# A change to a kernel

A Trainium2 kernel in Tile. Each change is traced through the code before it is run; then its result is given, and at the end why.

## The inputs

From the reference program:

~~~python
D_MODEL = 2048
BATCH = 1
SEQ = 256
DEPTH = 1
D_MIX = D_MODEL
D_FOX = D_MIX // 2
D_HGRN = D_MIX - D_FOX
FOX_HEADS = 8
FOX_HEAD_DIM = D_FOX // FOX_HEADS
HGRN_EXPAND = 128
HGRN_HEADS = D_HGRN // HGRN_EXPAND
HGRN_DV = D_HGRN // HGRN_HEADS
D_FF = 5632
CONV_WIDTH = 3
PLE_DIM = 256
Q_BLOCK = 128
CHUNK = 64
EPS = 1e-6
OFF_FOX_K = D_FOX
OFF_FOX_V = 2 * D_FOX
OFF_FOX_F = 3 * D_FOX
OFF_HG_Q = OFF_FOX_F + FOX_HEADS
OFF_HG_F = OFF_HG_Q + D_HGRN
OFF_HG_I = OFF_HG_F + D_HGRN
OFF_HG_G = OFF_HG_I + D_HGRN
N_IN = OFF_HG_G + D_HGRN
N_MIXERS = 2
GRID_W = 64
NA_HEADS = 16
NA_HEAD_DIM = D_MODEL // NA_HEADS
WIN_H = 8
WIN_W = 16
ML_PROJ_FACTOR = 2
ML_INNER = ML_PROJ_FACTOR * D_MODEL
ML_HEADS = 4
ML_HEAD_DIM = ML_INNER // ML_HEADS
ML_QKV_BLOCK = 4
ML_CONV_K = 4
ML_CHUNK = 64
MLP_HIDDEN = 4 * D_MODEL
RMS_EPS = 1e-6
LN_EPS = 1e-5
_drawn_inputs = setup_inputs
def setup_inputs(seed=0):
    out = dict(first_inputs(seed))
    for name, value in second_inputs(seed + 1).items():
        if name != "x":
            out[name + "_2"] = value
    return out
def setup_inputs(seed=0):
    import zlib
    import numpy as np
    out = dict(_drawn_inputs(seed))
    spreads = {}
    factors = {'g_mix_pre': 3.326,
     'g_hgrn_out': 8.0,
     'g_mix_post': 7.411,
     'g_ffn_pre': 7.154,
     'conv_b': 7.525,
     'g_ffn_post': 8.0,
     'g_ple_in': 8.0,
     'g_ple_post': 8.0,
     'norm_mix_2': 8.0,
     'norm_mlp_2': 13.58,
     'na_q_gain_2': 8.0,
     'na_k_gain_2': 8.0,
     'na_rel_bias_2': 5.902}
    for name, (base, spread) in spreads.items():
        noise = np.random.default_rng([zlib.crc32(name.encode()), seed]).standard_normal(out[name].shape)
        drawn = base * np.exp(spread * noise) if base else spread * noise
        out[name] = __import__('jax').numpy.asarray(drawn.astype(out[name].dtype))
    for name, factor in factors.items():
        out[name] = (out[name] * factor).astype(out[name].dtype)
    return out
~~~

## The kernel

This version passes the check below. Parts that the changes do not touch are left out, as marked.

~~~python
import math
from contextlib import ExitStack
import concourse.bass as bass
import concourse.tile as tile
from concourse import mybir
from concourse._compat import with_exitstack
F32 = mybir.dt.float32
F32R = mybir.dt.float32r
U8 = mybir.dt.uint8
AF = mybir.ActivationFunctionType
ALU = mybir.AluOpType
AX = mybir.AxisListType.X
P = 128
T = 256
D = 2048
KD = D // P
DF = 5632
HID = 8192
N_IN = 7176
# ... lines 20 to 25 stand in the diff
C_QG = C_CB + 88
C_KG = C_QG + 1
C_BF = C_KG + 1
# ... lines 29 to 35 stand in the diff
    nc = tc.nc
    PSUM = bass.MemoryType.PSUM
    cp = ctx.enter_context(tc.tile_pool(name="cp", bufs=1))
    sp = ctx.enter_context(tc.tile_pool(name="sp", bufs=4))
# ... lines 40 to 74 stand in the diff
            t = xp.tile([P, 4, 512], F32R, name="xt")
            out_.append(t)
        return out_
    def xk(tiles, k):
        return tiles[k // 4][:, k % 4, :]
    def put(dst, a, n, src):
# ... lines 81 to 187 stand in the diff
            fg = s1.tile([P, H * T], F32, name="fg")
            q = s1.tile([P, H * T], F32, name="q")
            kk = s1.tile([P, H * T], F32, name="kk")
            cu = s1.tile([P, H * T], F32, name="cu")
# ... lines 192 to 199 stand in the diff
            nc.scalar.activation(t1, t1, AF.Ln, bias=1.0)
            nc.vector.scalar_tensor_tensor(kk, fg, 0.0, t1, ALU.max, ALU.add)
# ... lines 202 to 213 stand in the diff
                    ps = aux.tile([P, 512], F32, name="ps")
                    for j in range(2):
                        o = (2 * hp + j) * T
                        for b in range(2):
                            sl = slice(o + b * P, o + (b + 1) * P)
                            nc.tensor.matmul(ps[:, j * T + b * P:j * T + (b + 1) * P], lhs[:, sl], rhs[:, sl], start=True, stop=True)
                    m = lv[:, li * P:(li + 1) * P]
                    for b, so in ((0, 0), (1, 256)):
                        nc.vector.copy_predicated(S[:, 2 * hp:2 * hp + 2, so:so + P], m.unsqueeze(1).to_broadcast([P, 2, P]),
                                                  ps.rearrange("p (j b t) -> p j b t", j=2, b=2)[:, :, b, :])
            end = blk(cu)[:, :, 63:64]
            E = s1.tile([P, H * T], F32, name="E", bufs=2)
            nc.vector.tensor_sub(blk(E), end.to_broadcast([P, 4 * H, 64]), blk(cu))
# ... lines 227 to 229 left out
            E2 = s1.tile([P, H * T], F32, name="E", bufs=2)
# ... lines 231 to 237 left out
            ps = aux.tile([P, 512], F32, name="ps")
# ... lines 239 to 241 left out
            for li in range(1, 7):
# ... lines 243 to 246 left out
                if b > 1:
                    E = s1.tile([P, H * T], F32, name="E", bufs=2)
# ... lines 249 to 254 left out
                else:
                    E = s1.tile([P, H * T], F32, name="E", bufs=2)
                    nc.scalar.activation(seg(E)[:, :, 1, :], seg(gl)[:, :, 1, :], AF.Exp)
                    nc.scalar.copy(seg(QK)[:, :, 0, :], seg(kk)[:, :, 0, :])
                    nc.vector.tensor_mul(seg(QK)[:, :, 1, :], seg(q)[:, :, 1, :], seg(E)[:, :, 1, :])
                products(QK, QK, li)
            products(kk, q, 7)
            for tt in range(2):
                po = aux.tile([P, 512], F32, name="ps")
                for h in range(H):
                    o, hs = po[:, h * P:(h + 1) * P], slice(h * P, (h + 1) * P)
                    if tt == 0:
                        nc.tensor.matmul(o, S[:, h, 0:P], iv[:, 0, hs], start=True, stop=True)
                    else:
                        nc.tensor.matmul(o, S[:, h, P:2 * P], iv[:, 0, hs], start=True, stop=False)
# ... lines 270 to 276 stand in the diff
                nc.vector.tensor_mul(y3(y), y3(po), r[:, :H].unsqueeze(2).to_broadcast([P, H, P]))
                nc.vector.tensor_mul(y3(y), y3(y), vc[:, C_GH:C_GH + P].unsqueeze(1).to_broadcast([P, H, P]))
                nc.vector.tensor_mul(y, y, sg[:, tt, :])
                pt = aux.tile([P, 512], F32, name="ps")
                for h in range(H):
                    nc.tensor.transpose(pt[:, h * P:(h + 1) * P], y[:, h * P:(h + 1) * P], ident)
                hi = AT[2 + g][:, :, tt * P:(tt + 1) * P]
                nc.scalar.copy(hi, y3(pt))
                nc.vector.tensor_sub(AT[2 + g][:, :, T + tt * P:T + (tt + 1) * P], y3(pt), hi.bitcast(F32))
        vf = s1.tile([P, 2, 1032], F32, name="vf")
        ls = s1.tile([P, 2, 8], F32, name="ls")
        cq = s1.tile([P, 2, 8], F32, name="cq")
# ... lines 289 to 295 stand in the diff
            nc.scalar.activation(t, f, AF.Abs)
            nc.scalar.activation(t, t, AF.Exp, scale=-1.0)
            nc.scalar.activation(t, t, AF.Ln, bias=1.0)
            nc.vector.scalar_tensor_tensor(ls, f, 0.0, t, ALU.min, ALU.subtract)
            ps = aux.tile([P, 512], F32, name="ps")
            nc.tensor.matmul(ps[:, :8], tri, ls[:, 0, :], start=True, stop=True)
            nc.tensor.matmul(ps[:, 8:16], ones, ls[:, 0, :], start=True, stop=False)
            nc.tensor.matmul(ps[:, 8:16], tri, ls[:, 1, :], start=False, stop=True)
            nc.vector.tensor_copy(cq.rearrange("p h n -> p (h n)"), ps[:, :16])
            ps = aux.tile([P, 512], F32, name="ps")
            nc.tensor.matmul(ps[:8, :P], ls[:, 0, :], tri, start=True, stop=True)
            nc.tensor.matmul(ps[:8, P:T], ls[:, 0, :], ones, start=True, stop=False)
            nc.tensor.matmul(ps[:8, P:T], ls[:, 1, :], tri, start=False, stop=True)
            nc.vector.tensor_scalar_mul(cT, ps[:8, :T], -1.0)
# ... lines 310 to 317 stand in the diff
                t = s1.tile([P, 384], F32, name="pr", bufs=2)
                mx = sp.tile([P, 2], F32, name="mx")
                sm = sp.tile([P, 2], F32, name="sm")
                ps = aux.tile([P, 512], F32, name="ps")
                for qt, n, a in ((0, P, 0), (1, T, P)):
                    o = ps[:, a:a + n]
# ... lines 324 to 326 left out
                    nc.vector.scalar_tensor_tensor(s, o, cq[:, qt, hd:hd + 1], cs[:, K_MSK + T - n:K_MSK + T], ALU.add, ALU.add)
                    nc.vector.reduce_max(mx[:, qt:qt + 1], s, axis=AX, negate=True)
                    nc.scalar.activation(s, s, AF.Exp, bias=mx[:, qt:qt + 1], accum_out=sm[:, qt:qt + 1])
# ... lines 330 to 332 left out
                pt = aux.tile([P, 512], F32, name="ps")
                for b in range(3):
                    nc.tensor.transpose(pt[:, b * P:(b + 1) * P], t[:, b * P:(b + 1) * P], ident)
                pT = s1.tile([P, 384], F32, name="pT", bufs=2)
                nc.scalar.copy(pT, pt[:, :384])
                po = aux.tile([P, 512], F32, name="ps")
                hs = slice(hd * P, (hd + 1) * P)
                nc.tensor.matmul(po[:, :P], vf[:, 0, hs], pT[:, :P], start=True, stop=True)
                nc.tensor.matmul(po[:, P:T], vf[:, 0, hs], pT[:, P:T], start=True, stop=False)
                nc.tensor.matmul(po[:, P:T], vf[:, 1, hs], pT[:, T:], start=False, stop=True)
                put(xk(AT, hd), 0, T, po[:, :T])
        hgrn(0)
        hgrn(1)
        fox_vf()
        for hp in range(4):
# ... lines 348 to 477 stand in the diff
                tk = s3.tile([P, 2, 512], F32, name="tk", bufs=1)
                def evac(h, ps, tk=tk):
                    sh = sp.tile([P, 8], F32, name="ss")
                    for a in range(4):
                        j = s3.tile([P, P], F32, name="junk")
                        nc.scalar.activation(j, ps[:, a * P:(a + 1) * P], AF.Square, scale=rs[h][:, :1], accum_out=sh[:, a:a + 1])
                    r = rstd_of(sh[:, :4], 4, 1.0 / P)
# ... lines 485 to 491 stand in the diff
                        for h in range(2):
                            hd = 2 * ap_ + a
                            nc.tensor.transpose(pt[:, a * T + h * P:a * T + (h + 1) * P], tk[:, h, hd * P:(hd + 1) * P], ident)
                    nc.scalar.mul(hT[:, 2 * ap_:2 * ap_ + 2, :].rearrange("p a t -> p (a t)"), pt, vc[:, gcol:gcol + 1])
                qk.append(hT)
            for a in range(4):
                hd = 4 * ch + a
                bt = s3.tile([P, 512], F32, name="bt")
                nc.sync.dma_start(bt, na_bias[hd])
                ps = aux.tile([P, 512], F32, name="ps")
# ... lines 502 to 508 left out
                for qt in range(2):
                    nc.scalar.activation(t[:, qt, :], t[:, qt, :], AF.Exp, bias=mx[:, qt:qt + 1], accum_out=sm[:, qt:qt + 1])
# ... lines 511 to 513 left out
                pt = aux.tile([P, 512], F32, name="ps")
                for kt in range(2):
                    for qt in range(2):
                        nc.tensor.transpose(pt[:, kt * T + qt * P:kt * T + (qt + 1) * P], t[:, qt, kt * P:(kt + 1) * P], ident)
                pT = s3.tile([P, 512], F32, name="pT")
                nc.scalar.copy(pT, pt)
                po = aux.tile([P, 512], F32, name="ps")
                for kt in range(2):
# ... lines 522 to 570 stand in the diff
    i = np.arange(P)
    c[:, K_ID:K_ID + P] = np.eye(P)
# ... lines 573 to 579 stand in the diff
        m[:, n] = (s == t) if b == 0 else (s // (2 * b) == t // (2 * b)) & (s % (2 * b) < b) & (t % (2 * b) >= b)
    return c, m.reshape(P, -1)
def _arrays(inputs):
    import numpy as np
    g = {k: np.asarray(v) for k, v in inputs.items()}
    col = lambda a: a.reshape(-1, P).T
    vec = np.zeros((P, N_VEC), np.float32)
    for c, n in ((C_GIN, "g_mix_pre"), (C_GFFN, "g_ffn_pre"), (C_GPLE, "g_ple_in"), (C_GNA, "norm_mix_2"), (C_GMLP, "norm_mlp_2")):
        vec[:, c:c + KD] = col(g[n][0])
    for j in range(3):
        vec[:, C_CW + j * 88:C_CW + (j + 1) * 88] = col(g["conv_w"][0, j])
    vec[:, C_CB:C_CB + 88] = col(g["conv_b"][0])
    vec[:, C_QG] = g["na_q_gain_2"][0]
    vec[:, C_KG] = g["na_k_gain_2"][0]
    vec[:, C_BF:C_BF + 8] = g["b_fox_f"][0][None, :]
    vec[:, C_GH:C_GH + P] = g["g_hgrn_out"][0][None, :]
    rel = g["na_rel_bias_2"][0]
    t = np.arange(T)
    r, c = t // 64, t % 64
    start = np.clip(c - 8, 0, 48)
    dr = r[None, :] - r[:, None] + 7
    dc = c[None, :] - c[:, None]
    inside = (c[None, :] >= start[:, None]) & (c[None, :] < start[:, None] + 16)
# ... lines 603 to 615 stand in the diff
    from concourse.bass_utils import run_bass_kernel_spmd
    nc = bacc.Bacc("TRN2", target_bir_lowering=False, num_devices=1)
    arrays, args = {}, []
    for name, a in _arrays(inputs).items():
        a = np.ascontiguousarray(a)
        arrays[f"in_{name}"] = a
        args.append(nc.dram_tensor(f"in_{name}", a.shape, mybir.dt.from_np(a.dtype), kind="ExternalInput").ap())
    args.append(nc.dram_tensor("out_h", (T, D), F32, kind="ExternalOutput").ap())
# ... lines 624 to 626 left out
    return r.results[0]["out_h"].reshape(1, T, D)
~~~

## The check

Each version is built for the chip and then run in the instruction-level simulator with its race detector on. The run must end, and the outputs must be finite and agree with the reference within bounds. A version can fail by a data race, a semaphore race, a deadlock, NaN or inf, wrong values, a read of memory that it has not written, or a refusal by the build. The simulator fills memory that was never written with NaN and refuses most reads of bytes that still belong to an earlier tile. Tile gives a tile its slot at its first write; tiles of one tag take their slots in the order in which the code first writes them, while other ready work may be reordered; a deadlock over slots is found when the kernel is built.

## Change 1, to the kernel above

~~~diff
--- before.py
+++ after.py
@@ -20,6 +20,7 @@
 EPS = 1e-6
 NEG = -1e30
 LEVELS = (64, 32, 16, 8, 4, 2, 1, 0)
+H4 = 4 * T
 C_GIN, C_GFFN, C_GPLE, C_GNA, C_GMLP = 0, 16, 32, 48, 64
 C_CW = 80
 C_CB = C_CW + 3 * 88
@@ -29,7 +30,38 @@
 C_GH = C_BF + 8
 N_VEC = C_GH + 128
 K_ID, K_TRI, K_ONE, K_MSK, K_RST = 0, 128, 256, 384, 640
-N_CST = K_RST + 512
+N_CST = K_RST + T
+FFN_PHASES = ((0, 12), (12, 12), (24, 12), (36, 8))
+MLP_PHASES = ((0, 12), (12, 12), (24, 12), (36, 12), (48, 12), (60, 4))
+def _groups():
+    kd = list(range(KD))
+    chunks = [[(c * 512, 512)] for c in range(4)]
+    g = {}
+    a = []
+    for i in range(2):
+        a += [([(5128 + i * 512, 512)], kd), ([(6152 + i * 512, 512)], kd)]
+        a += [([(c + i * 512 + d * T, T)], kd) for c in (4104, 3080) for d in range(2)]
+    a += [([(2048 + c * 344, 344)], kd) for c in range(3)]
+    for i in range(4):
+        a += [([(i * T, T)], kd), ([(1024 + i * T, T)], kd)]
+    g["w_in"] = a
+    g["w_out"] = [(c, list(range(8, 16)) + list(range(8))) for c in chunks]
+    a = [([(0, T), (DF, T)], kd)]
+    for f in range(2, DF // P, 2):
+        a += [([(f * P, T)], kd), ([(DF + f * P, T)], kd)]
+    g["w_up"] = a
+    g["w_down"] = [(c, list(range(f, f + n))) for f, n in FFN_PHASES for c in chunks]
+    g["w_gate"] = [(c, kd) for c in chunks]
+    g["w_proj"] = [(c, [0, 1]) for c in chunks]
+    g["w_qkv"] = [([(w * D + c * 512, 512)], kd) for c in range(4) for w in (2, 0, 1)]
+    g["w_o"] = [(c, kd) for c in chunks]
+    g["w1"] = [([(0, 512)], kd)] + [([(f * P, T)], kd) for f in range(4, HID // P, 2)]
+    g["w2"] = [(c, list(range(f, f + n))) for f, n in MLP_PHASES for c in chunks]
+    return g
+def _blocks(cols, ks):
+    cn = sum(n for _, n in cols)
+    per = 2048 // cn
+    return [(a, min(per, len(ks) - a)) for a in range(0, len(ks), per)], cn
 @with_exitstack
 def kernel_body(ctx: ExitStack, tc: tile.TileContext, x, p_t, w_in, w_out, g_mix_post, w_up, w_down,
                            g_ffn_post, w_gate, w_proj, g_ple_post, w_qkv, w_o, w1, w2, na_bias, vec, cst, lvl, out, stop=99):
@@ -40,35 +72,48 @@
     xp = ctx.enter_context(tc.tile_pool(name="xp", bufs=8))
     rawp = ctx.enter_context(tc.tile_pool(name="rawp", bufs=2))
     wp = ctx.enter_context(tc.tile_pool(name="wp", bufs=6))
-    mm = ctx.enter_context(tc.tile_pool(name="mm", bufs=5, space=PSUM))
-    aux = ctx.enter_context(tc.tile_pool(name="aux", bufs=3, space=PSUM))
+    mm = ctx.enter_context(tc.tile_pool(name="mm", bufs=2, space=PSUM))
+    aux = ctx.enter_context(tc.tile_pool(name="aux", bufs=4, space=PSUM))
     cs = cp.tile([P, N_CST], F32, name="cs")
     vc = cp.tile([P, N_VEC], F32, name="vc")
     lv = cp.tile([P, len(LEVELS) * P], U8, name="lv")
     eps = cp.tile([P, 1], F32, name="eps")
-    nc.sync.dma_start(cs[:, :K_TRI], cst[:, :K_TRI])
-    nc.sync.dma_start(vc, vec)
+    nc.scalar.dma_start(cs[:, :K_TRI], cst[:, :K_TRI])
+    nc.scalar.dma_start(vc[:, :C_CW], vec[:, :C_CW])
     nc.gpsimd.memset(eps, EPS)
     ident = cs[:, K_ID:K_ID + P]
     def high():
         return tc.high_priority(offset=4000)
-    def weights(w, k0, kn, c0, cn):
-        per, sub = 2048 // cn, 1024 // cn
-        for a in range(0, kn, per):
-            n = min(per, kn - a)
-            raw = rawp.tile([P, per, cn], F32, name="raw")
-            r0 = (k0 + a) * P
-            with high():
-                nc.sync.dma_start(raw[:, :n, :], w[r0:r0 + n * P, c0:c0 + cn].rearrange("(k p) c -> p k c", p=P))
-            for b in range(0, n, sub):
-                m = min(sub, n - b)
-                hi = wp.tile([P, sub, cn], F32R, name="hi")
-                lo = wp.tile([P, sub, cn], F32R, name="lo")
+    srcs = {"w_in": w_in, "w_out": w_out, "w_up": w_up, "w_down": w_down, "w_gate": w_gate, "w_proj": w_proj,
+            "w_qkv": w_qkv, "w_o": w_o, "w1": w1, "w2": w2}
+    todo = {k: list(v) for k, v in _groups().items()}
+    at = dict.fromkeys(srcs, 0)
+    def weights(name, hook=None):
+        cols, ks = todo[name].pop(0)
+        blocks, cn = _blocks(cols, ks)
+        offs = []
+        for _, n in blocks:
+            offs.append(at[name])
+            at[name] += P * n * cn
+        def tiles():
+            sub = 1024 // cn
+            for (_, n), o in zip(blocks, offs):
+                raw = rawp.tile([P, 2048], F32, name="raw")
                 with high():
-                    nc.scalar.copy(hi[:, :m, :], raw[:, b:b + m, :])
-                    nc.vector.tensor_sub(lo[:, :m, :], raw[:, b:b + m, :], hi[:, :m, :].bitcast(F32))
-                for j in range(m):
-                    yield hi[:, j, :], lo[:, j, :]
+                    nc.sync.dma_start(raw[:, :n * cn], srcs[name][o:o + P * n * cn].rearrange("(p f) -> p f", p=P))
+                if hook:
+                    hook.pop(0)()
+                for b in range(0, n, sub):
+                    m = min(sub, n - b)
+                    hi = wp.tile([P, 1024], F32R, name="hi")
+                    lo = wp.tile([P, 1024], F32R, name="lo")
+                    src = raw[:, b * cn:(b + m) * cn]
+                    with high():
+                        nc.scalar.copy(hi[:, :m * cn], src)
+                        nc.vector.tensor_sub(lo[:, :m * cn], src, hi[:, :m * cn].bitcast(F32))
+                    for j in range(m):
+                        yield hi[:, j * cn:(j + 1) * cn], lo[:, j * cn:(j + 1) * cn]
+        return tiles()
     def xtiles(n):
         out_ = []
         for _ in range(n):
@@ -81,107 +126,121 @@
         hi = dst[:, a:a + n]
         nc.scalar.copy(hi, src)
         nc.vector.tensor_sub(dst[:, T + a:T + a + n], src, hi.bitcast(F32))
-    def xform(parts, cn, evac):
-        acc = []
-        for _ in range(2):
-            t = mm.tile([P, 512], F32, name="acc")
-            acc.append(t)
-        n = len(parts)
-        for i, (xt, it) in enumerate(parts):
+    def xform(xs, it, cn, evac, lead=0, pre=None):
+        acc = mm.tile([P, 2, 512], F32, name="acc")
+        n = len(xs)
+        ws = {}
+        for i in range(n + lead):
+            if i < n:
+                if pre:
+                    pre(i)
+                ws[i] = next(it)
+            for h, j in ((0, i), (1, i - lead)):
+                if not 0 <= j < n:
+                    continue
+                wh, wl = ws[j]
+                xh, xl = xs[j][:, h * P:(h + 1) * P], xs[j][:, T + h * P:T + (h + 1) * P]
+                o = acc[:, h, :cn]
+                nc.tensor.matmul(o, xh, wh, start=(j == 0), stop=False)
+                nc.tensor.matmul(o, xh, wl, start=False, stop=False)
+                nc.tensor.matmul(o, xl, wh, start=False, stop=(j == n - 1))
+                if j == n - 1:
+                    evac(h, o)
+    def wform(xs, it, evac):
+        acc = mm.tile([P, 2, 512], F32, name="acc")
+        n = len(xs)
+        for i, x_ in enumerate(xs):
             wh, wl = next(it)
-            for h in range(2):
-                xh, xl = xt[:, h * P:(h + 1) * P], xt[:, T + h * P:T + (h + 1) * P]
-                nc.tensor.matmul(acc[h][:, :cn], xh, wh, start=(i == 0), stop=False)
-                nc.tensor.matmul(acc[h][:, :cn], xh, wl, start=False, stop=False)
-                nc.tensor.matmul(acc[h][:, :cn], xl, wh, start=False, stop=(i == n - 1))
-        for h in range(2):
-            evac(h, acc[h][:, :cn])
-    def wform(parts, nf, evac):
-        acc = []
-        for _ in range(nf):
-            t = mm.tile([P, 512], F32, name="acc")
-            acc.append(t)
-        n = len(parts)
-        for i, (xt, it) in enumerate(parts):
-            wh, wl = next(it)
-            for f in range(nf):
-                fs = slice(f * P, (f + 1) * P)
+            for f in range(2):
+                fs, o = slice(f * P, (f + 1) * P), acc[:, f, :]
                 if i == n - 1:
-                    nc.tensor.matmul(acc[f][:, T:], wl[:, fs], xt[:, :T], start=False, stop=False)
-                    nc.tensor.matmul(acc[f], wh[:, fs], xt, start=(n == 1), stop=True)
+                    nc.tensor.matmul(o[:, T:], wl[:, fs], x_[:, :T], start=False, stop=False)
+                    nc.tensor.matmul(o, wh[:, fs], x_, start=False, stop=True)
                 else:
-                    nc.tensor.matmul(acc[f], wh[:, fs], xt, start=(i == 0), stop=False)
-                    nc.tensor.matmul(acc[f][:, T:], wl[:, fs], xt[:, :T], start=False, stop=False)
-        for f in range(nf):
-            evac(f, acc[f])
-    def parts_of(tiles, ks, it):
-        return [(xk(tiles, k), it) for k in ks]
+                    nc.tensor.matmul(o, wh[:, fs], x_, start=(i == 0), stop=False)
+                    nc.tensor.matmul(o[:, T:], wl[:, fs], x_[:, :T], start=False, stop=False)
+        evac(acc)
+    def ktiles(tiles, ks):
+        return [xk(tiles, k) for k in ks]
+    def add_halves(pool, dst, ps):
+        r = pool.tile([P, 2, T], F32, name="right")
+        nc.scalar.copy(r, ps[:, :, T:])
+        nc.vector.tensor_add(dst, ps[:, :, :T], r)
     def rstd_of(ss, n, scale):
         r = sp.tile([P, 16], F32, name="rstd")
         nc.scalar.activation(r[:, :n], ss, AF.Sqrt, scale=scale, bias=eps)
         nc.vector.reciprocal(r[:, :n], r[:, :n])
         return r
-    def sumsq(junkp, dst, src):
+    def sumsq(junkp, dst, src, name="junk"):
         n = src.shape[-1]
-        j = junkp.tile([P, n], F32, name="junk")
+        j = junkp.tile([P, n], F32, name=name)
         nc.scalar.activation(j, src, AF.Square, accum_out=dst)
     def total(ss4):
         t = sp.tile([P, 1], F32, name="tot")
         nc.vector.reduce_sum(t, ss4, axis=AX)
         return t
-    def diag_of(r):
-        d = sp.tile([P, P], F32, name="diag", bufs=2)
-        nc.vector.tensor_scalar_mul(d, ident, r)
-        return d
-    def transpose_in(src, half, diag, gcol, tiles):
-        for g in range(4):
+    def transpose_in(src, half, c, gcol, tiles):
+        ps = aux.tile([P, 512], F32, name="ps")
+        for j in range(4):
+            nc.tensor.transpose(ps[:, j * P:(j + 1) * P], src[:, c * 512 + j * P:c * 512 + (j + 1) * P], ident)
+        a = half * P
+        for j in range(4):
+            k = 4 * c + j
+            dst = xk(tiles, k)
+            hi, gc = dst[:, a:a + P], vc[:, gcol + k:gcol + k + 1]
+            sj = ps[:, j * P:(j + 1) * P]
+            nc.scalar.mul(hi, sj, gc)
+            nc.vector.scalar_tensor_tensor(dst[:, T + a:T + a + P], sj, gc, hi.bitcast(F32), ALU.mult, ALU.subtract)
+    XT = xtiles(4)
+    tri, ones = cs[:, K_TRI:K_TRI + P], cs[:, K_ONE:K_ONE + P]
+    rx = cp.tile([P, 2], F32, name="rx")
+    rrow = cp.tile([P, T], F32, name="rrow")
+    rrowq = cp.tile([P, T], F32, name="rrowq")
+    xin = []
+    for _ in range(2):
+        t = xp.tile([P, D], F32, name="xt")
+        xin.append(t)
+    def load_x(c):
+        for h in range(2):
+            with high():
+                nc.sync.dma_start(xin[h][:, c * 512:(c + 1) * 512], x[h * P:(h + 1) * P, c * 512:(c + 1) * 512])
+    with tc.tile_pool(name="s1", bufs=1) as s1:
+        def load_rest():
+            lf = s1.tile([P, H4], F32, name="E", bufs=2)
+            nc.sync.dma_start(cs[:, K_TRI:], cst[:, K_TRI:])
+            nc.sync.dma_start(vc[:, C_CW:], vec[:, C_CW:])
+            nc.sync.dma_start(lf, lvl)
+            nc.gpsimd.tensor_copy(lv, lf)
+        def enter(i):
+            if i % 4 == 0:
+                for h in range(2):
+                    transpose_in(xin[h], h, i // 4, C_GIN, XT)
+            if i == KD - 1:
+                x_stats()
+                x_rows()
+        def in_w(evac):
+            wform(ktiles(XT, range(KD)), weights("w_in"), evac)
+        def in_x(cn, evac, **kw):
+            xform(ktiles(XT, range(KD)), weights("w_in", kw.pop("hook", None)), cn, evac, **kw)
+        def x_stats():
+            for h in range(2):
+                ss = sp.tile([P, 8], F32, name="ss")
+                for c in range(4):
+                    sumsq(s1, ss[:, c:c + 1], xin[h][:, c * 512:(c + 1) * 512], "y")
+                r = rstd_of(total(ss[:, :4]), 1, 1.0 / D)
+                nc.vector.tensor_copy(rx[:, h:h + 1], r[:, :1])
+        def x_rows():
             ps = aux.tile([P, 512], F32, name="ps")
-            for j in range(4):
-                k = 4 * g + j
-                o = ps[:, j * P:(j + 1) * P]
-                if diag is None:
-                    nc.tensor.transpose(o, src[:, k * P:(k + 1) * P], ident)
-                else:
-                    nc.tensor.matmul(o, src[:, k * P:(k + 1) * P], diag, start=True, stop=True)
-            for j in range(4):
-                k = 4 * g + j
-                dst = xk(tiles, k)
-                a = half * P
-                hi, gc = dst[:, a:a + P], vc[:, gcol + k:gcol + k + 1]
-                s = ps[:, j * P:(j + 1) * P]
-                nc.scalar.mul(hi, s, gc)
-                nc.vector.scalar_tensor_tensor(dst[:, T + a:T + a + P], s, gc, hi.bitcast(F32), ALU.mult, ALU.subtract)
-    XT = xtiles(4)
-    with tc.tile_pool(name="s0", bufs=1) as s0:
-        x0 = s0.tile([P, 2, D], F32, name="x0")
-        for h in range(2):
-            for c in range(4):
-                nc.sync.dma_start(x0[:, h, c * 512:(c + 1) * 512], x[h * P:(h + 1) * P, c * 512:(c + 1) * 512])
-        nc.sync.dma_start(cs[:, K_TRI:], cst[:, K_TRI:])
-        lf = s0.tile([P, len(LEVELS) * P], F32, name="lf")
-        nc.sync.dma_start(lf, lvl)
-        nc.gpsimd.tensor_copy(lv, lf)
-        for h in range(2):
-            ss = sp.tile([P, 8], F32, name="ss")
-            for c in range(4):
-                sumsq(s0, ss[:, c:c + 1], x0[:, h, c * 512:(c + 1) * 512])
-            r = rstd_of(total(ss[:, :4]), 1, 1.0 / D)
-            transpose_in(x0[:, h, :], h, diag_of(r[:, :1]), C_GIN, XT)
-    AT = xtiles(4)
-    tri, ones = cs[:, K_TRI:K_TRI + P], cs[:, K_ONE:K_ONE + P]
-    with tc.tile_pool(name="s1", bufs=1) as s1:
-        def in_w(c0, nf, evac):
-            wform(parts_of(XT, range(KD), weights(w_in, 0, KD, c0, nf * P)), nf, evac)
-        def in_x(c0, cn, evac):
-            xform(parts_of(XT, range(KD), weights(w_in, 0, KD, c0, cn)), cn, evac)
-        def both(dst, ps, scale=1.0):
-            r = s1.tile([P, T], F32, name="right", bufs=2)
-            if scale == 1.0:
-                nc.scalar.copy(r, ps[:, T:])
-                nc.vector.tensor_add(dst, ps[:, :T], r)
-            else:
-                nc.scalar.mul(r, ps[:, T:], scale)
-                nc.vector.scalar_tensor_tensor(dst, ps[:, :T], scale, r, ALU.mult, ALU.add)
+            for h in range(2):
+                d = s1.tile([P, P], F32, name="y")
+                nc.vector.tensor_scalar_mul(d, ident, rx[:, h:h + 1])
+                nc.tensor.matmul(ps[:, h * P:(h + 1) * P], ones, d, start=True, stop=True)
+            nc.scalar.copy(rrow, ps[:, :T])
+            nc.scalar.mul(rrowq, ps[:, :T], 128 ** -0.5)
+        def both(dst, ps, row_):
+            add_halves(s1, dst, ps)
+            nc.vector.tensor_mul(dst, dst, row_.unsqueeze(1).to_broadcast([P, 2, T]))
+        AT = xtiles(4)
         def hgrn(g):
             H = 4
             blk = lambda t: t.rearrange("p (n b) -> p n b", b=64)
@@ -192,8 +251,16 @@
             iv = s1.tile([P, 2, 512], F32, name="iv")
             sg = s1.tile([P, 2, 512], F32, name="sg")
             S = s1.tile([P, H, 384], F32, name="S")
+            pair = lambda t, d: t[:, 2 * d * T:2 * (d + 1) * T].rearrange("p (f t) -> p f t", f=2)
+            ev_i = lambda h, ps: nc.scalar.mul(iv[:, h, :], ps, rx[:, h:h + 1])
+            if g == 0:
+                load_x(0)
+                in_x(512, ev_i, pre=enter, hook=[lambda: load_x(1), lambda: load_x(2), lambda: load_x(3), load_rest])
+            else:
+                in_x(512, ev_i)
+            in_x(512, lambda h, ps: nc.scalar.activation(sg[:, h, :], ps, AF.Silu, scale=rx[:, h:h + 1]))
             for d in range(2):
-                in_w(4104 + g * 512 + d * T, 2, lambda f, ps, d=d: both(fg[:, (2 * d + f) * T:(2 * d + f + 1) * T], ps))
+                in_w(lambda ps, d=d: both(pair(fg, d), ps, rrow))
             t1 = s1.tile([P, H * T], F32, name="E", bufs=2)
             nc.scalar.activation(t1, fg, AF.Abs)
             nc.scalar.activation(t1, t1, AF.Exp, scale=-1.0)
@@ -202,12 +269,10 @@
             nc.scalar.activation(kk, kk, AF.Exp, scale=-1.0)
             gl = fg
             nc.vector.scalar_tensor_tensor(gl, fg, 0.0, t1, ALU.min, ALU.subtract)
-            for a in range(0, H * T, 512):
-                nc.vector.tensor_tensor_scan(cu[:, a:a + 512], cs[:, K_RST:], gl[:, a:a + 512], 0.0, ALU.mult, ALU.add)
+            for a in range(0, H * T, T):
+                nc.vector.tensor_tensor_scan(cu[:, a:a + T], cs[:, K_RST:], gl[:, a:a + T], 0.0, ALU.mult, ALU.add)
             for d in range(2):
-                in_w(3080 + g * 512 + d * T, 2, lambda f, ps, d=d: both(q[:, (2 * d + f) * T:(2 * d + f + 1) * T], ps))
-            in_x(5128 + g * 512, 512, lambda h, ps: nc.scalar.copy(iv[:, h, :], ps))
-            in_x(6152 + g * 512, 512, lambda h, ps: nc.scalar.activation(sg[:, h, :], ps, AF.Silu))
+                in_w(lambda ps, d=d: both(pair(q, d), ps, rrow))
             nc.gpsimd.memset(S, 0.0)
             def products(lhs, rhs, li):
                 for hp in range(2):
@@ -270,7 +335,7 @@
                         nc.tensor.matmul(o, S[:, h, 2 * P:], iv[:, 1, hs], start=False, stop=True)
                 ss = sp.tile([P, 8], F32, name="ss")
                 for h in range(H):
-                    sumsq(s1, ss[:, h:h + 1], po[:, h * P:(h + 1) * P])
+                    sumsq(s1, ss[:, h:h + 1], po[:, h * P:(h + 1) * P], "y")
                 r = rstd_of(ss[:, :H], H, 1.0 / P)
                 y = s1.tile([P, 512], F32, name="y")
                 y3 = lambda t: t.rearrange("p (h d) -> p h d", h=H)
@@ -289,7 +354,7 @@
         cT = s1.tile([8, T], F32, name="cT")
         def fox_vf():
             for c in range(3):
-                in_x(2048 + c * 344, 344, lambda h, ps, c=c: nc.scalar.copy(vf[:, h, c * 344:(c + 1) * 344], ps))
+                in_x(344, lambda h, ps, c=c: nc.scalar.mul(vf[:, h, c * 344:(c + 1) * 344], ps, rx[:, h:h + 1]))
             f = s1.tile([P, 2, 8], F32, name="f8")
             t = s1.tile([P, 2, 8], F32, name="t8")
             nc.vector.tensor_add(f, vf[:, :, 1024:], vc[:, C_BF:C_BF + 8].unsqueeze(1).to_broadcast([P, 2, 8]))
@@ -310,8 +375,8 @@
         def fox(hp):
             q = s1.tile([P, 2, T], F32, name="qf")
             k = s1.tile([P, 2, T], F32, name="kf")
-            in_w(hp * T, 2, lambda f, ps: both(q[:, f, :], ps, 128 ** -0.5))
-            in_w(1024 + hp * T, 2, lambda f, ps: both(k[:, f, :], ps))
+            in_w(lambda ps: both(q, ps, rrowq))
+            in_w(lambda ps: both(k, ps, rrow))
             for j in range(2):
                 hd = 2 * hp + j
                 sel = ident[:8, hd:hd + 1].to_broadcast([8, P])
@@ -348,130 +413,156 @@
             fox(hp)
     rp = ctx.enter_context(tc.tile_pool(name="rp", bufs=1))
     hh = rp.tile([P, 2, D], F32, name="hh")
-    mixp = ExitStack()
-    mp = mixp.enter_context(tc.tile_pool(name="mp", bufs=1))
-    s2 = mixp.enter_context(tc.tile_pool(name="s2", bufs=2))
+    part = ExitStack()
+    mp = part.enter_context(tc.tile_pool(name="mp", bufs=1))
+    s2 = part.enter_context(tc.tile_pool(name="s2", bufs=2))
     mix = mp.tile([P, 2, D], F32, name="mix")
     for h in range(2):
         nc.sync.dma_start(hh[:, h, :], x[h * P:(h + 1) * P, :])
-    def row(g):
-        t = mp.tile([P, D], F32, name="row")
-        nc.sync.dma_start(t, g.partition_broadcast(P))
+    def row(g, c):
+        t = s2.tile([P, 512], F32, name="row")
+        nc.sync.dma_start(t, g[c * 512:(c + 1) * 512].partition_broadcast(P))
         return t
-    def residual(h, ss, nss=None):
-        r = rstd_of(total(ss[h][:, :4]), 1, 1.0 / D)
-        n = sp.tile([P, 8], F32, name="nss")
-        for c in range(4):
-            s = slice(c * 512, (c + 1) * 512)
-            nc.vector.scalar_tensor_tensor(hh[:, h, s], mix[:, h, s], r[:, :1], hh[:, h, s], ALU.mult, ALU.add)
-            sumsq(rp, n[:, c:c + 1], hh[:, h, s])
-        return n
     def new_ss():
         o = []
         for _ in range(2):
             t = sp.tile([P, 8], F32, name="ss")
             o.append(t)
         return o
-    gr = row(g_mix_post)
+    def cols(c):
+        return slice(c * 512, (c + 1) * 512)
+    def add_mix(h, c, r):
+        nc.vector.scalar_tensor_tensor(hh[:, h, cols(c)], mix[:, h, cols(c)], r[:, :1], hh[:, h, cols(c)], ALU.mult, ALU.add)
+    def to_next(h, ss, gcol, tiles, rs, scaled=False):
+        r = rstd_of(total(ss[h][:, :4]), 1, 1.0 / D)
+        n = sp.tile([P, 8], F32, name="nss")
+        for c in range(4):
+            add_mix(h, c, r)
+            sumsq(rp, n[:, c:c + 1], hh[:, h, cols(c)])
+            if not scaled:
+                transpose_in(hh[:, h, :], h, c, gcol, tiles)
+        r = rstd_of(total(n[:, :4]), 1, 1.0 / D)
+        if scaled:
+            for c in range(4):
+                m = mix[:, h, cols(c)]
+                if c % 2:
+                    nc.scalar.mul(m, hh[:, h, cols(c)], r[:, :1])
+                else:
+                    nc.vector.tensor_scalar_mul(m, hh[:, h, cols(c)], r[:, :1])
+                transpose_in(mix[:, h, :], h, c, gcol, tiles)
+        rs.append(r)
+    LEAD = 6
     ss = new_ss()
-    order = list(range(8, 16)) + list(range(8))
+    XT = xtiles(4)
+    rs = []
     for c in range(4):
-        def evac(h, ps, c=c):
-            s = slice(c * 512, (c + 1) * 512)
+        gr = row(g_mix_post, c)
+        def evac(h, ps, c=c, gr=gr):
             sumsq(rp, ss[h][:, c:c + 1], ps)
-            nc.vector.tensor_mul(mix[:, h, s], ps, gr[:, s])
-        ita, itb = weights(w_out, 8, 8, c * 512, 512), weights(w_out, 0, 8, c * 512, 512)
-        xform(parts_of(AT, range(8, 16), ita) + parts_of(AT, range(8), itb), 512, evac)
-    XT = xtiles(4)
-    for h in range(2):
-        n = residual(h, ss)
-        r = rstd_of(total(n[:, :4]), 1, 1.0 / D)
-        transpose_in(hh[:, h, :], h, diag_of(r[:, :1]), C_GFFN, XT)
+            nc.vector.tensor_mul(mix[:, h, cols(c)], ps, gr)
+            if c == 3:
+                to_next(h, ss, C_GFFN, XT, rs, scaled=True)
+        xform(ktiles(AT, list(range(8, 16)) + list(range(8))), weights("w_out"), 512, evac, LEAD if c == 3 else 0)
     def dump():
-        mixp.close()
+        part.close()
         for h in range(2):
             nc.sync.dma_start(out[h * P:(h + 1) * P, :], hh[:, h, :])
     if stop == 1:
         return dump()
-    gr = row(g_ffn_post)
     ss = new_ss()
-    def conv(ps, ft, dst):
-        r = s2.tile([P, T], F32, name="right")
-        u = s2.tile([P, T], F32, name="u")
+    def conv(u, ft, dst):
         cw = lambda j: vc[:, C_CW + j * 88 + ft:C_CW + j * 88 + ft + 1]
-        nc.scalar.copy(r, ps[:, T:])
-        nc.vector.tensor_add(u, ps[:, :T], r)
         nc.scalar.activation(dst, u, AF.Identity, scale=cw(2), bias=vc[:, C_CB + ft:C_CB + ft + 1])
         nc.vector.scalar_tensor_tensor(dst[:, 1:], u[:, :T - 1], cw(1), dst[:, 1:], ALU.mult, ALU.add)
         nc.vector.scalar_tensor_tensor(dst[:, 2:], u[:, :T - 2], cw(0), dst[:, 2:], ALU.mult, ALU.add)
-    phases = ((0, 12), (12, 12), (24, 12), (36, 8))
-    for pi, (f0, fn) in enumerate(phases):
+    def put2(tiles, k, src):
+        d = tiles[k // 4][:, k % 4:k % 4 + 2, :]
+        nc.scalar.copy(d[:, :, :T], src)
+        nc.vector.tensor_sub(d[:, :, T:], src, d[:, :, :T].bitcast(F32))
+    def by_tokens(xs, it, use):
+        tk = s2.tile([P, 2, 512], F32, name="tk", bufs=1)
+        xform(xs, it, 512, lambda h, ps: nc.scalar.copy(tk[:, h, :], ps), lead=LEAD)
+        for i in range(2):
+            pt = aux.tile([P, 512], F32, name="ps")
+            for j in range(2):
+                for h in range(2):
+                    nc.tensor.transpose(pt[:, j * T + h * P:j * T + (h + 1) * P], tk[:, h, (2 * i + j) * P:(2 * i + j + 1) * P], ident)
+            use(i, pt.rearrange("p (j t) -> p j t", j=2))
+    def gated(f, HT, f0):
+        sgt = s2.tile([P, 2, T], F32, name="sgt")
+        def gate(u):
+            for j in range(2):
+                conv(u[:, j, :], f + j, sgt[:, j, :])
+            nc.scalar.activation(sgt, sgt, AF.Silu)
+        def up(u):
+            t = s2.tile([P, 2, T], F32, name="cu")
+            for j in range(2):
+                conv(u[:, j, :], 44 + f + j, t[:, j, :])
+            nc.vector.tensor_mul(t, t, sgt)
+            put2(HT, f - f0, t)
+        if f == 0:
+            by_tokens(ktiles(XT, range(KD)), weights("w_up"), lambda i, u: (gate, up)[i](u))
+        else:
+            for g in (gate, up):
+                def ev(ps, g=g):
+                    u = s2.tile([P, 2, T], F32, name="u")
+                    add_halves(s2, u, ps)
+                    g(u)
+                wform(ktiles(XT, range(KD)), weights("w_up"), ev)
+    for pi, (f0, fn) in enumerate(FFN_PHASES):
         HT = xtiles(fn // 4)
         for f in range(f0, f0 + fn, 2):
-            sgt = s2.tile([P, 2, T], F32, name="sgt")
-            def ev_gate(j, ps, f=f, sgt=sgt):
-                conv(ps, f + j, sgt[:, j, :])
-                nc.scalar.activation(sgt[:, j, :], sgt[:, j, :], AF.Silu)
-            def ev_up(j, ps, f=f, sgt=sgt, HT=HT, f0=f0):
-                t = s2.tile([P, T], F32, name="cu")
-                conv(ps, 44 + f + j, t)
-                nc.vector.tensor_mul(t, t, sgt[:, j, :])
-                put(xk(HT, f + j - f0), 0, T, t)
-            wform(parts_of(XT, range(KD), weights(w_up, 0, KD, f * P, T)), 2, ev_gate)
-            wform(parts_of(XT, range(KD), weights(w_up, 0, KD, DF + f * P, T)), 2, ev_up)
+            gated(f, HT, f0)
+        last = pi == len(FFN_PHASES) - 1
+        if last:
+            XT = xtiles(4)
+            rs = []
         for c in range(4):
+            if last:
+                gr = row(g_ffn_post, c)
             def evac(h, ps, c=c, pi=pi):
-                s = slice(c * 512, (c + 1) * 512)
+                m = mix[:, h, cols(c)]
                 if pi == 0:
-                    nc.scalar.copy(mix[:, h, s], ps)
+                    nc.scalar.copy(m, ps)
                 else:
-                    nc.vector.tensor_add(mix[:, h, s], mix[:, h, s], ps)
-                if pi == len(phases) - 1:
-                    sumsq(rp, ss[h][:, c:c + 1], mix[:, h, s])
-                    nc.vector.tensor_mul(mix[:, h, s], mix[:, h, s], gr[:, s])
-            xform(parts_of(HT, range(fn), weights(w_down, f0, fn, c * 512, 512)), 512, evac)
-    XT = xtiles(4)
-    rs = []
-    for h in range(2):
-        n = residual(h, ss)
-        rs.append(rstd_of(total(n[:, :4]), 1, 1.0 / D))
-        transpose_in(hh[:, h, :], h, None, C_GPLE, XT)
+                    nc.vector.tensor_add(m, m, ps)
+                if last:
+                    sumsq(rp, ss[h][:, c:c + 1], m)
+                    nc.vector.tensor_mul(m, m, gr)
+                    if c == 3:
+                        to_next(h, ss, C_GPLE, XT, rs)
+            xform(ktiles(HT, range(fn)), weights("w_down"), 512, evac, LEAD if last and c == 3 else 0)
     if stop == 2:
         return dump()
-    gr = row(g_ple_post)
     ss = new_ss()
-    pe = s2.tile([P, 2, T], F32, name="pe", bufs=1)
+    pe = s2.tile([P, 2, T], F32, name="tk", bufs=1)
     nc.sync.dma_start(pe, p_t.rearrange("(k p) t -> p k t", p=P))
     PT = s2.tile([P, 2, 512], F32R, name="PT", bufs=1)
     nc.scalar.copy(PT[:, :, :T], pe)
     nc.vector.tensor_sub(PT[:, :, T:], pe, PT[:, :, :T].bitcast(F32))
+    xs, XT, rg, rs = ktiles(XT, range(KD)), xtiles(4), rs, []
     for c in range(4):
-        s = slice(c * 512, (c + 1) * 512)
+        gr = row(g_ple_post, c)
         e = s2.tile([P, 2, 512], F32, name="e", bufs=1)
-        it = weights(w_proj, 0, 2, c * 512, 512)
-        xform([(PT[:, k, :], it) for k in range(2)], 512, lambda h, ps: nc.vector.tensor_copy(e[:, h, :], ps))
-        def evac(h, ps, c=c, s=s, e=e):
+        xform([PT[:, 0, :], PT[:, 1, :]], weights("w_proj"), 512, lambda h, ps: nc.vector.tensor_copy(e[:, h, :], ps))
+        def evac(h, ps, c=c, e=e, gr=gr):
             g = s2.tile([P, 512], F32, name="gate")
-            nc.scalar.activation(g, ps, AF.Sigmoid, scale=rs[h][:, :1])
+            nc.scalar.activation(g, ps, AF.Sigmoid, scale=rg[h][:, :1])
             nc.vector.tensor_mul(g, g, e[:, h, :])
             sumsq(rp, ss[h][:, c:c + 1], g)
-            nc.vector.tensor_mul(mix[:, h, s], g, gr[:, s])
-        xform(parts_of(XT, range(KD), weights(w_gate, 0, KD, c * 512, 512)), 512, evac)
-    XT = xtiles(4)
-    rs = []
-    for h in range(2):
-        n = residual(h, ss)
-        rs.append(rstd_of(total(n[:, :4]), 1, 1.0 / D))
-        transpose_in(hh[:, h, :], h, None, C_GNA, XT)
+            nc.vector.tensor_mul(mix[:, h, cols(c)], g, gr)
+            if c == 3:
+                to_next(h, ss, C_GNA, XT, rs)
+        xform(xs, weights("w_gate"), 512, evac, LEAD if c in (0, 3) else 0)
+    part.close()
     if stop == 3:
         return dump()
-    mixp.close()
     AT = xtiles(4)
     with tc.tile_pool(name="s3", bufs=2) as s3:
         for ch in range(4):
             vv = s3.tile([P, 2, 512], F32, name="vv")
-            xform(parts_of(XT, range(KD), weights(w_qkv, 0, KD, 2 * D + ch * 512, 512)), 512,
-                  lambda h, ps: nc.scalar.mul(vv[:, h, :], ps, rs[h][:, :1]))
+            xform(ktiles(XT, range(KD)), weights("w_qkv"), 512, lambda h, ps: nc.scalar.mul(vv[:, h, :], ps, rs[h][:, :1]),
+                  LEAD if ch == 0 else 0)
             qk = []
             for w, gcol in ((0, C_QG), (1, C_KG)):
                 hT = s3.tile([P, 4, T], F32, name=f"hT{w}", bufs=1)
@@ -485,7 +576,7 @@
                     nc.vector.tensor_scalar_mul(r[:, :4], r[:, :4], rs[h][:, :1])
                     v3 = lambda t: t.rearrange("p (a d) -> p a d", a=4)
                     nc.vector.tensor_mul(v3(tk[:, h, :]), v3(ps), r[:, :4].unsqueeze(2).to_broadcast([P, 4, P]))
-                xform(parts_of(XT, range(KD), weights(w_qkv, 0, KD, w * D + ch * 512, 512)), 512, evac)
+                xform(ktiles(XT, range(KD)), weights("w_qkv"), 512, evac)
                 for ap_ in range(2):
                     pt = aux.tile([P, 512], F32, name="ps")
                     for a in range(2):
@@ -522,49 +613,57 @@
                     nc.tensor.matmul(po[:, :T], vv[:, kt, a * P:(a + 1) * P], pT[:, kt * T:(kt + 1) * T], start=(kt == 0), stop=(kt == 1))
                 put(xk(AT, hd), 0, T, po[:, :T])
     nss = new_ss()
+    XT = xtiles(4)
+    rs = []
     for c in range(4):
         def evac(h, ps, c=c):
-            s = slice(c * 512, (c + 1) * 512)
-            nc.vector.tensor_add(hh[:, h, s], ps, hh[:, h, s])
-            sumsq(rp, nss[h][:, c:c + 1], hh[:, h, s])
-        xform(parts_of(AT, range(KD), weights(w_o, 0, KD, c * 512, 512)), 512, evac)
-    XT = xtiles(4)
-    rs = []
-    for h in range(2):
-        r = rstd_of(total(nss[h][:, :4]), 1, 1.0 / D)
-        nc.vector.tensor_mul(r[:, 1:2], r[:, 0:1], r[:, 0:1])
-        rs.append(r)
-        transpose_in(hh[:, h, :], h, None, C_GMLP, XT)
+            nc.vector.tensor_add(hh[:, h, cols(c)], ps, hh[:, h, cols(c)])
+            transpose_in(hh[:, h, :], h, c, C_GMLP, XT)
+            sumsq(rp, nss[h][:, c:c + 1], hh[:, h, cols(c)])
+            if c == 3:
+                r = rstd_of(total(nss[h][:, :4]), 1, 1.0 / D)
+                nc.vector.tensor_mul(r[:, 1:2], r[:, 0:1], r[:, 0:1])
+                rs.append(r)
+        xform(ktiles(AT, range(KD)), weights("w_o"), 512, evac, LEAD if c == 3 else 0)
     if stop == 4:
         return dump()
-    mp = mixp.enter_context(tc.tile_pool(name="mp2", bufs=1))
-    s2 = mixp.enter_context(tc.tile_pool(name="s4", bufs=2))
+    mp = part.enter_context(tc.tile_pool(name="mp2", bufs=1))
+    s2 = part.enter_context(tc.tile_pool(name="s4", bufs=2))
     mix = mp.tile([P, 2, D], F32, name="mix")
-    NP = 6
-    phases = [(12 * i, min(12, 64 - 12 * i)) for i in range(NP)]
-    for pi, (f0, fn) in enumerate(phases):
+    def square(f, HT, f0):
+        def use(i, u):
+            a = s2.tile([P, 2, T], F32, name="a")
+            nc.scalar.activation(a, u, AF.Relu)
+            nc.vector.tensor_mul(a, a, a)
+            put2(HT, f + 2 * i - f0, a)
+        if f == 0:
+            by_tokens(ktiles(XT, range(KD)), weights("w1"), use)
+        else:
+            def ev(ps):
+                a = s2.tile([P, 2, T], F32, name="u")
+                add_halves(s2, a, ps)
+                nc.vector.scalar_tensor_tensor(a, a, 0.0, a, ALU.max, ALU.mult)
+                put2(HT, f - f0, a)
+            wform(ktiles(XT, range(KD)), weights("w1"), ev)
+    for pi, (f0, fn) in enumerate(MLP_PHASES):
         HT = xtiles(fn // 4)
-        for f in range(f0, f0 + fn, 2):
-            def ev(j, ps, f=f, HT=HT, f0=f0):
-                r = s2.tile([P, T], F32, name="right")
-                a = s2.tile([P, T], F32, name="u")
-                nc.scalar.copy(r, ps[:, T:])
-                nc.vector.tensor_add(a, ps[:, :T], r)
-                nc.vector.scalar_tensor_tensor(a, a, 0.0, a, ALU.max, ALU.mult)
-                put(xk(HT, f + j - f0), 0, T, a)
-            wform(parts_of(XT, range(KD), weights(w1, 0, KD, f * P, T)), 2, ev)
+        for f in [0] * (pi == 0) + list(range(f0 + 4 * (pi == 0), f0 + fn, 2)):
+            square(f, HT, f0)
+        last = pi == len(MLP_PHASES) - 1
         for c in range(4):
             def evac(h, ps, c=c, pi=pi):
-                s = slice(c * 512, (c + 1) * 512)
+                m = mix[:, h, cols(c)]
                 if pi == 0:
-                    nc.scalar.copy(mix[:, h, s], ps)
+                    nc.scalar.copy(m, ps)
                 else:
-                    nc.vector.tensor_add(mix[:, h, s], mix[:, h, s], ps)
-                if pi == NP - 1:
-                    nc.vector.scalar_tensor_tensor(hh[:, h, s], mix[:, h, s], rs[h][:, 1:2], hh[:, h, s], ALU.mult, ALU.add)
-                    nc.sync.dma_start(out[h * P:(h + 1) * P, s], hh[:, h, s])
-            xform(parts_of(HT, range(fn), weights(w2, f0, fn, c * 512, 512)), 512, evac)
-    mixp.close()
+                    nc.vector.tensor_add(m, m, ps)
+                if last:
+                    add_mix(h, c, rs[h][:, 1:2])
+                    nc.sync.dma_start(out[h * P:(h + 1) * P, cols(c)], hh[:, h, cols(c)])
+            xform(ktiles(HT, range(fn)), weights("w2"), 512, evac)
+    part.close()
+_ARGS = ("x", "p_t", "w_in", "w_out", "g_mix_post", "w_up", "w_down", "g_ffn_post", "w_gate", "w_proj", "g_ple_post", "w_qkv",
+         "w_o", "w1", "w2", "na_bias", "vec", "cst", "lvl")
 def _constants():
     import numpy as np
     c = np.zeros((P, N_CST), np.float32)
@@ -573,7 +672,7 @@
     c[:, K_TRI:K_TRI + P] = i[:, None] <= i[None, :]
     c[:, K_ONE:K_ONE + P] = 1.0
     c[:, K_MSK + P:K_MSK + 2 * P] = np.where(i[:, None] >= i[None, :], 0.0, NEG)
-    c[:, K_RST:] = np.arange(512) % 64 != 0
+    c[:, K_RST:] = np.arange(T) % 64 != 0
     m = np.zeros((P, len(LEVELS), P), np.float32)
     s, t = i[:, None], i[None, :]
     for n, b in enumerate(LEVELS):
@@ -603,13 +702,22 @@
     bias = np.where(inside[None], rel[:, dr, np.clip(dc + 15, 0, 30)], np.float32(NEG))
     bias = np.ascontiguousarray(bias.reshape(16, 2, P, T).transpose(0, 2, 1, 3).reshape(16, P, 512))
     cst, lvl = _constants()
-    return {
-        "x": g["x"][0], "p_t": np.ascontiguousarray(g["p"][0, 0].T), "w_in": g["w_in"][0], "w_out": g["w_out"][0],
-        "g_mix_post": g["g_mix_post"][0], "w_up": g["w_up"][0], "w_down": g["w_down"][0], "g_ffn_post": g["g_ffn_post"][0],
-        "w_gate": g["w_ple_gate"][0], "w_proj": g["w_ple_proj"][0], "g_ple_post": g["g_ple_post"][0],
-        "w_qkv": g["na_w_qkv_2"][0], "w_o": g["na_w_o_2"][0], "w1": g["mlp_w1_2"][0], "w2": g["mlp_w2_2"][0],
-        "na_bias": bias, "vec": vec, "cst": cst, "lvl": lvl,
-    }
+    groups = _groups()
+    def packed(w, name):
+        parts = []
+        for cols, ks in groups[name]:
+            for a, n in _blocks(cols, ks)[0]:
+                k = [w[i * P:(i + 1) * P] for i in ks[a:a + n]]
+                b = np.stack([np.concatenate([m[:, c:c + w_] for c, w_ in cols], axis=1) for m in k], axis=1)
+                parts.append(b.reshape(-1))
+        return np.concatenate(parts)
+    src = {"w_in": "w_in", "w_out": "w_out", "w_up": "w_up", "w_down": "w_down", "w_gate": "w_ple_gate", "w_proj": "w_ple_proj",
+           "w_qkv": "na_w_qkv_2", "w_o": "na_w_o_2", "w1": "mlp_w1_2", "w2": "mlp_w2_2"}
+    o = {"x": g["x"][0], "p_t": np.ascontiguousarray(g["p"][0, 0].T), "g_mix_post": g["g_mix_post"][0],
+         "g_ffn_post": g["g_ffn_post"][0], "g_ple_post": g["g_ple_post"][0]}
+    o.update((k, packed(g[n][0], k)) for k, n in src.items())
+    o.update(na_bias=bias, vec=vec, cst=cst, lvl=lvl)
+    return {k: o[k] for k in _ARGS}
 def kernel(**inputs):
     import numpy as np
     import concourse.bacc as bacc
~~~

### Trace

1. Hunks in order.
- Constants: `H4`=1024; `N_CST` 1152→896; `_groups` and `_blocks` fix the weight order.
- PSUM pools: `mm` 5→2, `aux` 3→4; `vc` load split at column 80; `weights` reads packed 1-D arrays and runs a `hook`.
- `xform`/`wform`: one two-bank `acc`, `lead`, `pre`; `xin` joins tag `xt`; new `rx`, `rrow`, `rrowq`; `s0` and `diag` removed.
- `hgrn`: `iv`, `sg` first; scan width 256; junk under tag `y`.
- `fox_vf`, `fox`: scaled by `rx`, `rrow`, `rrowq`.
- Middle part: `row` per chunk in `s2`; `to_next` inside `evac`; `by_tokens`, `gated`, `put2`; `pe` under tag `tk`.
- `w_qkv`, `w_o`, MLP: new calls, transposes inside `evac`.
- Host: `packed`, `_ARGS`.

2. PSUM space. `acc` is `[P, 2, 512]` fp32, two banks; 2×2 + 4 = 8 banks, exactly the eight that exist. Each matmul output `acc[:, h, :cn]` or `acc[:, f, :]` stays in one bank, at most 512 columns.

3. Accumulation bits. The Trainium skill, "PSUM — Partial Sum Buffer", states that a starting matmul clears the written-bits of the bank holding its output only. Can half 1's late `start=(j == 0)` (trip i=6 with lead 6) clear half 0's group? It writes `acc[:, 1, :cn]`, the other bank. The transposes of `enter` and `to_next` go to `aux` tiles. `wform` drops `start=(n == 1)`, but every call passes `range(KD)`, so n=16 and trip 0 starts all 512 columns.

4. First `in_x`, by hand. cn=512, per=4, four blocks, four hooks; `pre(i)` runs before `next(it)`.
- i=0: `enter` reads chunk 0 (`load_x(0)` precedes); the hook loads chunk 1.
- i=4: reads chunk 1, loads chunk 2. i=8: reads chunk 2, loads chunk 3.
- i=12: reads chunk 3; the hook is `load_rest`.
- i=15: `x_stats` writes `rx`; `x_rows` reads `ones`, written at i=12; `ev_i` reads `rx` later in the same trip.
Gain columns 0..79 lie inside `vc[:, :C_CW]`; conv and head gains are read after `load_rest`. `lf` is 1024 wide, as is `lvl` (8×128). Every first read follows its write.

5. Tag `xt`, 8 slots of 8192 bytes (`xin` is 2048×4, the same size).
- Start: `xin` 2 + `XT` 4 = 6; `xin` is last read in `x_stats`, before `AT[2]` is written; then `XT`+`AT` = 8.
- `w_out` c=3: `AT` + new `XT` = 8, old `XT` finished in `fox(3)`.
- FFN: 4+3; last phase `HT` 2 + new `XT` 4.
- PLE c=3: `xs` 4 + new `XT` 4 = 8 while half 1 still reads `xs`.
- `w_o` c=0: `AT` + one new tile.
The count never passes 8.

6. Tags `hi`/`lo`, 6 slots, with lead 6. sub=2, so trip i holds tiles (i−6)//2 to i//2: i=6 holds 0..3, i=15 holds 4..7. Four are live. For `w_down` with n=8, all four tiles fit.

7. Small tags. `y` (one slot): junk, then `d` (write, matmul, release, twice), and in `hgrn` four junks before `y` is written; no two overlap. `tk` is finished at f=0, long before `pe`. `row` holds one chunk per `xform` in two slots. No slot cycle forms.

8. Weight order against use. `w_in`: 5128, 6152, 4104 twice, 3080 twice per group, matching `iv`, `sg`, `fg`, `q`; three of 344; then q/k pairs. `w_out` uses k 8..15, 0..7 on both sides. `w_up` group 0 is gate columns 0..255 then `DF`..; `use(0)` is `gate`, `use(1)` is `up`. `w_qkv` runs (2,0,1) as `vv`, q, k. `w1` group 0 covers f=0..3, and the loop gives [0,4,6,8,10]. `packed` flattens `[P, n, cn]`, read back by `(p f) -> p f`. For cn=344: blocks 5,5,5,1; 1720 ≤ 2048, 688 ≤ 1024. Host and device agree.

9. Normalisation. `ones`ᵀ·diag(`rx`) gives `rrow[p, t]` = rstd of token t, applied along the free axis of `wform` results; `xform` results have tokens on partitions and take `rx[:, h:h + 1]`, inside `Silu` as `scale`. The conv needs scaled input: `scaled=True` writes `mix` only after `add_mix` has read it, and phase 0 overwrites it by `nc.scalar.copy(m, ps)`. PLE's sigmoid uses `rg`, bound to the old `rs` on the right-hand side. The 256-wide scan resets every 64, as before. The arithmetic matches the earlier version up to rounding.

10. New operands. `conv` under `by_tokens` reads `u` from PSUM: `scalar_tensor_tensor(dst[:, 1:], u[:, :T - 1], cw(1), dst[:, 1:], ...)` has one PSUM tensor input, which is legal. ScalarE on j=1 and VectorE on j=0 share bank `pt`; Tile serialises two engines on one bank within a tensor. In `add_halves` the add reads `r`, so it follows the copy. `evac(0, o)` reads bank 0 while TensorE writes bank 1. GpSimd touches only SBUF.

11. SBUF during `s1`: `cs` −1024, `rrow`/`rrowq`/`rx` +2080, `diag` −1024, `junk` −512; `right` stays 2048. Net −480 bytes.

12. SBUF in the middle part, bytes per partition, padded to 32.
- `cp`: 3584 + 2304 + 1024 + 32 + 32 + 1024 + 1024 = 9024.
- `sp`×4: `rstd` 256, `tot`, `ss`, `nss`, `mx`, `sm` 128 each = 896.
- `xp` 65536, `rawp` 16384, `wp` 49152 = 131072.
- `rp` 16384 + 2048 = 18432; `mp` 16384.
- `s2`: `row`, `sgt`, `cu`, `u`, `right`, `gate` at 2×2048; `tk`, `PT`, `e` at 4096: 36864.
Total 212672. The Trainium skill, "SBUF — State Buffer", gives 224 KiB less 16 KiB of scratch, about 208 KiB. The margin is only about 160 bytes. Any `sp` tags in the omitted lines cannot be counted. The `s4` stage needs only 16384 beside `mix`.

13. Weighing. Steps 3 to 10 found no unwritten read, slot cycle, bank conflict or index mismatch. The one near fault is the space total of step 12, which would show as a refusal by the build; on the printed lines it fits by only about 160 bytes. The riskiest new access is the read of `ones` and `rx` inside the first `in_x`, closed by `load_rest` at i=12 and `if i == KD - 1: x_stats()`. The version is forecast to pass, with lack of SBUF space the main alternative.

Verdict before the run: it passes the check (chance of passing: 62 in 100).

### Result

The version passed the check.

## Why change 1 passed

A near version read memory that it had not written, or went out of bounds:

~~~text
RuntimeError: Attempt to read data for sbuf tensor rx_87 (id: 14) accessed memory that's uninitialized
~~~

From that version to this one:

~~~diff
--- before.py
+++ after.py
@@ -216,4 +216,7 @@
                 for h in range(2):
                     transpose_in(xin[h], h, i // 4, C_GIN, XT)
+            if i == KD - 1:
+                x_stats()
+                x_rows()
         def in_w(evac):
             wform(ktiles(XT, range(KD)), weights("w_in"), evac)
@@ -254,6 +257,4 @@
                 load_x(0)
                 in_x(512, ev_i, pre=enter, hook=[lambda: load_x(1), lambda: load_x(2), lambda: load_x(3), load_rest])
-                x_stats()
-                x_rows()
             else:
                 in_x(512, ev_i)
~~~

The weak place is the first `in_x(512, ev_i, pre=enter, ...)` of `hgrn(0)`. The new `xform` calls `evac(h, o)` inside its own loop, at `if j == n - 1`, so `ev_i`, `nc.scalar.mul(iv[:, h, :], ps, rx[:, h:h + 1])`, is emitted before the call returns. The deciding rule comes from the code: the write of `rx` must be emitted ahead of that read, since dependencies are tracked in the order of emission.

The line that keeps it right is `if i == KD - 1: x_stats()` in `enter`. `pre(15)` runs at the top of trip 15, before both `evac` calls of that trip (lead 0), and `x_stats` writes `rx[:, h:h + 1]` for both halves. Its inputs are complete: `load_x(3)` is the hook at trip 8, and `ones` for `x_rows` arrives through `load_rest` at trip 12.

In the near version `x_stats()` and `x_rows()` stood after that call, so `ev_i` came before any write of `rx`. The message names `rx_87` as "uninitialized". It does not name the instruction; the reader is likely that `nc.scalar.mul`, the first read of `rx` emitted there. On a chip the same order would likely scale `iv` by stale SBUF bytes (not run). The simulator pass settles nothing about the chip.

The trace in hindsight. The forecast was right. Step 4 decided it: "`x_stats` writes `rx`" at i=15, read by `ev_i` later in that trip; step 13 named this as the riskiest access, which is where the near version broke. The sums recount: 8 banks in step 2, −480 in step 11, 212672 against about 208 KiB in step 12. Step 12 rested on left-out lines for further `sp` tags and on an approximate limit; steps 7 and 11 also passed over left-out parts of `hgrn`. The pass settles the open doubt on SBUF space, and shows that the build found no slot deadlock on tags `xt`, `y` or `rstd`.

To carry over. When a change moves a normalisation scale into an `evac` callback that runs inside the matmul helper, check that the scale tile's write is emitted before the helper's first `evac` call, not after the call that contains the read.
